# A change to a kernel

A Trainium2 kernel in raw Bass. Each change is traced through the code before it is run; then its result is given, and at the end why.

## The inputs

From the reference program:

~~~python
D_MODEL = 1024
BATCH = 1
SEQ = 256
DEPTH = 2
N_A = DEPTH // 2
N_B = DEPTH - N_A
HEAD_DIM = 64
CHUNK = 128
N_SG = 12
SG_WIDTH = N_SG * HEAD_DIM
DIL_PAIRS = ((128, 1), (512, 4), (2048, 16))
HEADS_PER_DIL = 4
N_DIL_HEADS = HEADS_PER_DIL * len(DIL_PAIRS)
DIL_Q_WIDTH = N_DIL_HEADS * HEAD_DIM
DIL_OUT_WIDTH = HEADS_PER_DIL * HEAD_DIM
N_MEM = 256
MEM_HEADS = 4
MEM_WIDTH = MEM_HEADS * HEAD_DIM
N_EXPERTS = 16
N_EXPERT_GROUPS = 4
EXPERTS_PER_GROUP = N_EXPERTS // N_EXPERT_GROUPS
TOP_K = 2
D_EXPERT = 1024
MOE_BLOCK = 128
ALPHA = (2 * DEPTH) ** 0.25
BETA = (8 * DEPTH) ** -0.25
LN_EPS = 1e-5
ATT_SCALE = 1.0 / math.sqrt(HEAD_DIM)
RET_HEADS = 8
RET_DK = 64
RET_DV = 128
RET_CHUNK = 128
RET_THETA = 10000.0
DSA_HEADS = 8
DSA_DIM = 64
ROT_DIM = DSA_DIM // 4
ROPE_THETA = 500000.0
IDX_HEADS = 4
IDX_DIM = 64
TOPK_MAX = 256
Q_BLOCK = 128
RWKV_HEADS = 8
RWKV_DIM = 64
DECAY_LORA = 64
AAA_LORA = 64
GATE_LORA = 128
RWKV_GN_EPS = 64e-5
D_FF = 2816
RMS_EPS = 1e-6
def setup_inputs(seed=0):
    out = dict(first_inputs(seed))
    for name, value in second_inputs(seed + 1).items():
        if name != "x":
            out[name + "_2"] = value
    return out
def setup_inputs(seed=0):
    import zlib
    import numpy as np
    out = dict(_drawn_inputs(seed))
    spreads = {}
    factors = {'sg_ln_g': 7.659,
     'sg_ln_b': 3.231,
     'norm_ffa_2': 2.7,
     'rwkv_w2_2': 8.0,
     'rwkv_a0_2': 2.848,
     'rwkv_k_k_2': 26.378,
     'rwkv_k_a_2': 5.21,
     'rwkv_ln_w_2': 16.819,
     'rwkv_ln_b_2': 23.986,
     'norm_ffb_2': 4.198,
     'norm_final_2': 22.842}
    for name, (base, spread) in spreads.items():
        noise = np.random.default_rng([zlib.crc32(name.encode()), seed]).standard_normal(out[name].shape)
        drawn = base * np.exp(spread * noise) if base else spread * noise
        out[name] = __import__('jax').numpy.asarray(drawn.astype(out[name].dtype))
    for name, factor in factors.items():
        out[name] = (out[name] * factor).astype(out[name].dtype)
    return out
~~~

## The kernel

This version passes the check below. Parts that the changes do not touch are left out, as marked.

~~~python
from contextlib import ExitStack
import math
import numpy as np
import concourse.bass as bass
from concourse import mybir
F32 = mybir.dt.float32
F32R = mybir.dt.float32r
I32 = mybir.dt.int32
ALU = mybir.AluOpType
ACT = mybir.ActivationFunctionType
AX = mybir.AxisListType
P = 128
D = 1024
KC = D // P
SEQ = 256
T = SEQ // P
LAYERS = 2
HD = 64
SG = 768
N_SG = SG // HD
DIL_HEADS, DIL_OUT = 12, 4
DILATIONS = (1, 4, 16)
DIL_WINDOW = 128
MEM_HEADS, MEM_W = 4, 256
EXPERTS, GROUPS = 16, 4
# ... lines 26 to 28 left out
RH, RDV = 8, 128
# ... lines 30 to 37 left out
SCALE = 1.0 / math.sqrt(HD)
# ... lines 39 to 42 left out
SLOTS = 8
RAW, HIGHS = 5, 3
EXPERT_SLOTS = 12
BANKS = 4
BLK = 256
# ... lines 48 to 59 left out
PV_STEP = P // LAYERS
# ... lines 61 to 76 left out
def constants():
# ... lines 78 to 93 left out
    two = {}
# ... lines 95 to 130 left out
class Counter:
    def __init__(self, semaphore, step=1, start=0):
        self.semaphore, self.step, self.n, self.base = semaphore, step, start, 0
    def value(self, n):
        v = n * self.step
        return v if isinstance(self.base, int) and self.base == 0 else self.base + v
    def next(self, k=1):
        self.n += k
        return self.value(self.n)
    def peek(self):
        return self.value(self.n + 1)
class Ring:
    def __init__(self, size):
        self.size, self.n, self.rounds = size, 0, 0
    def take(self):
        place, turn = self.n % self.size, self.n // self.size
        self.n += 1
        return place, turn
    def value(self, turn, step=1):
        v = turn * step
        return v if isinstance(self.rounds, int) and self.rounds == 0 else self.rounds * step + v
def build(nc, a, out, regions=("A", "moe0", "B", "moe1", "two"), layers_two=LAYERS):
    (c1_at, _), (c2_at, _) = constants()
    NC = max(max(v[1] for v in c1_at.values()), max(v[1] for v in c2_at.values()))
    with ExitStack() as ctx:
        def sb(name, shape, dt=F32):
            return ctx.enter_context(nc.sbuf_tensor(name, shape, dt))
        def sem(name):
            return ctx.enter_context(nc.semaphore(name))
# ... lines 160 to 165 left out
        X = sb("x_tok", [P, T, D])
        XT, XH = sb_twice("x_chan", [P, KC, SEQ])
# ... lines 168 to 170 left out
        ARENA = 21760
        W, W_parts = sb_twice("arena", [P, ARENA])
        ps = ctx.enter_context(nc.psum_tensor("psum", [P, 8, 512], F32))
        def view(at, *shape, of=W):
            size = int(np.prod(shape))
            assert at + size <= ARENA, (at, shape)
            v = of[:, at:at + size]
            if len(shape) == 2:
                v = v.rearrange("p (a b) -> p a b", b=shape[1])
            elif len(shape) == 3:
                v = v.rearrange("p (a b c) -> p a b c", b=shape[1], c=shape[2])
            elif len(shape) == 4:
                v = v.rearrange("p (a b c d) -> p a b c d", b=shape[1], c=shape[2], d=shape[3])
            return v
        class Layout:
            def __init__(self, at=0):
                self.at = at
            def __call__(self, *shape, of=W):
                v = view(self.at, *shape, of=of)
                self.at += int(np.prod(shape))
                return v
        def tab(at, name, *shape):
            lo, hi = at[name]
            v = C[:, lo:hi]
            if shape:
                v = v.rearrange("p (a b) -> p a b", b=shape[-1])
            return v
        ident = tab(c1_at, "ident")
        def stage_semaphores(tag, slots):
            return ([sem(f"piece_full{b}{tag}") for b in range(BANKS)],
                    [sem(f"piece_free{b}{tag}") for b in range(BANKS)],
                    [sem(f"slot_loaded{s}{tag}") for s in range(slots)],
# ... lines 203 to 209 stand in the diff
            nonlocal s_full, s_free, s_slot, s_acc_full, s_acc_free, s_used, s_v2p, s_a2p, s_v2a, s_a2v
            s_full, s_free, s_slot, s_acc_full, s_acc_free, s_used, s_v2p, s_a2p, s_v2a, s_a2v = semaphores
        s_aj = sem("sum_job_used")
        s_result = sem("result_in_x")
        s_nb = sem("passes_known")
        s_hi, s_split = sem("high_parts"), sem("weights_split")
        s_gates = sem("gates_full")
# ... lines 217 to 222 stand in the diff
        s_load = {n: sem(f"loaded_{n}") for n in
                  ("norms", "x", "mem", "tables1", "tables2", "ident", "sgw", "router", "brouter", "gb", "rows", "lora", "w0")}
        s_out = sem("stored")
        block = ctx.enter_context(nc.Block())
        class Engine:
            def __init__(self, eng, name):
                self.e, self.name = eng, name
                self.jobs, self.pieces = Ring(RING_OF["A"]), Ring(BANKS)
                self.next_high, self.in_high = 0, {}
                self.c = {k: Counter(s) for k, s in
                          (("acc", s_acc_full), ("accf", s_acc_free), ("v2p", s_v2p), ("a2p", s_a2p),
                           ("v2a", s_v2a), ("a2v", s_a2v), ("nb", s_nb), ("aj", s_aj),
                           ("hi", s_hi), ("split", s_split),
                           ("gates", s_gates), ("half", s_half), ("x", s_x), ("root", s_root_known), ("exp", s_exp))}
                for k, s in s_load.items():
                    self.c["l_" + k] = Counter(s, 16)
            def stage(self, name):
                use(SEMS[name])
                self.jobs, self.pieces = Ring(RING_OF[name]), Ring(BANKS)
                self.next_high, self.in_high = 0, {}
                for k in ("acc", "accf", "v2p", "a2p", "v2a", "a2v"):
# ... lines 244 to 297 left out
            def skip(self, k=1):
                self.pieces.n += k
            def take(self):
                return self.pieces.take()[0]
            def filled(self):
                return self.pieces.value((self.pieces.n - 1) // BANKS + 1)
            def emptied(self):
                return self.pieces.value((self.pieces.n - 1) // BANKS + 1)
            def read_out(self, n):
                return self.pieces.value(n // BANKS + 2)
        class Tensor(Engine):
            def pad(self):
                while self.pieces.n % BANKS:
                    b = self.take()
                    self.e.wait_ge(s_free[b], self.emptied())
# ... lines 313 to 315 left out
            def mm(self, *args, **kw):
                return nc.tensor.matmul(*args, **kw)
            def transposes(self, blocks):
                b = self.take()
                self.e.wait_ge(s_free[b], self.emptied())
                for lo, src, rows, cols in blocks:
                    last = nc.tensor.transpose(ps[0:cols, b, lo:lo + rows], src, ident[0:rows, 0:rows])
                last.then_inc(s_full[b], 1)
                return b
# ... lines 325 to 328 left out
            def gemm_tok(self, act, kc=KC, n=BLK, col=0, width=None, slot=None, first_inc=None):
                if slot is None:
                    slot = self.job()
                    self.e.wait_ge(s_slot[slot], self.landed())
                b = self.take()
                self.e.wait_ge(s_free[b], self.emptied())
                width = width or n
                w = ring[:, slot, :kc * width].rearrange("p (k n) -> p k n", n=width)
                for t in range(T):
                    for k in range(kc):
                        last = self.mm(ps[:, b, t * BLK:t * BLK + n], act[:, k, t * P:(t + 1) * P],
                                       w[:, k, col:col + n], start=(k == 0), stop=(k == kc - 1))
                        if first_inc and t == 0 and k == 0:
                            last.then_inc(first_inc, 1)
                last.then_inc(s_full[b], 1)
                return slot
            def gemm_chan(self, act, ready=None):
                slot = self.job()
                self.e.wait_ge(s_slot[slot], self.landed())
                b = self.take()
                self.e.wait_ge(s_free[b], self.emptied())
# ... lines 350 to 357 left out
        class Stream(Engine):
# ... lines 359 to 363 left out
            def wait_slot(self, held=()):
# ... lines 365 to 373 left out
            def load(self, src, n, width):
                s, r = self.jobs.take()
                self.wait_slot(() if self.before is None else (EXPERT_SLOTS - SLOTS + s,))
# ... lines 377 to 392 left out
        class Relay(Engine):
            def freed(self, jobs=1, pieces=1):
                for _ in range(pieces):
                    b, r = self.pieces.take()
                self.e.wait_ge(s_full[b], self.pieces.value(r + 1))
                self.jobs.n += jobs
                self.e.sem_inc(s_used, jobs)
            def pad(self):
# ... lines 401 to 403 left out
                if k:
                    b, r = (self.pieces.n - 1) % BANKS, (self.pieces.n - 1) // BANKS
                    self.e.wait_ge(s_full[b], self.pieces.value(r + 1))
# ... lines 407 to 411 left out
            def sync(self):
                self.e.drain()
# ... lines 414 to 423 left out
        small = sb("small", [P, 1152])
        tiny_at = [0]
        def tiny(*shape):
            size = int(np.prod(shape))
            lo = tiny_at[0]
            tiny_at[0] += size
            assert tiny_at[0] <= 1152
            r = small[:, lo:lo + size]
            if len(shape) == 2:
                r = r.rearrange("p (a b) -> p a b", b=shape[1])
            elif len(shape) == 3:
                r = r.rearrange("p (a b c) -> p a b c", b=shape[1], c=shape[2])
            return r
# ... lines 437 to 439 left out
        QM, MK0, MV0 = lay(2, SEQ), lay(2, SEQ), lay(T, MEM_W)
        PRB = lay(DIL_HEADS, T, SEQ)
        PTR = lay(2, T, SEQ)
        CAT, CAT_H = view(lay.at, KC, SEQ), lay(KC, SEQ, of=W_parts)
# ... lines 444 to 447 left out
        QT, KT, VV = lay(6, SEQ), lay(6, SEQ), lay(T, SG)
        SBUFF, BIAS = lay(2, T, SEQ), lay(2, T, SEQ)
        lay = Layout(after_mem)
        EXPERT_ROWS = [view(13568 + i * 2 * D, 2, D) for i in range(EXPERT_SLOTS - SLOTS)] + \
            [ring[:, i, :].rearrange("p (k n) -> p k n", n=D) for i in range(SLOTS)]
        FIRST_ROWS = [view(0, 2, D), view(8960, 2, D), view(11008, 2, D),
                      XT.rearrange("p c n -> p (c n)").rearrange("p (k n) -> p k n", n=D)]
        XG, PM, PG, PGT = lay(KC, P), lay(T, P), lay(T, P), lay(SEQ)
        SILU, HG, HT, YD = lay(2, 2 * BLK), lay(D), lay(KC, P), lay(D)
        LSUM, MX, NMX, RCP = (tiny(DIL_HEADS, T) for _ in range(4))
        ST, MVAR, RSTD = tiny(T, 12, 6)[:, :, 0:4, :], tiny(T, 2), tiny(T)
        EPS, LNEPS, READY = tiny(1), tiny(1), tiny(1)
        SGB = tiny(N_SG)
        NORMS = (("ln1_g", 0), ("ln1_b", 0), ("ln1_g", 1), ("ln1_b", 1), ("ln2_g", 0), ("ln2_b", 0))
        NORM_COLS = tiny(len(NORMS) * KC)
        NORM_ROWS = sb("norm_rows", [len(NORMS) * KC, P])
        TOP2, LOW2, BEST = tiny(T * GROUPS, 2), tiny(T * GROUPS, 2), tiny(T * GROUPS)
        SGBR = sb("sg_bias_rows", [N_SG, P])
        WR = sb("router_weights", [P, KC, EXPERTS])
        BR = tiny(EXPERTS)
        LG, PR, SEL, E01, GATES, POS, PSEL = (tiny(T, EXPERTS) for _ in range(7))
        GSUM, PAIR = tiny(T, 12), tiny(T, 4)
        WORK, WORK2, TOP = tiny(T, 24), tiny(T, 24), tiny(T, 8)
        CNT = tiny(8)
        POS2, GT2 = tiny(T, 2), tiny(T, 2)
        LSE, LW = tiny(DIL_HEADS, T), tiny(DIL_HEADS, T)
        LM, LS4 = tiny(DIL_OUT, T), tiny(DIL_OUT, T)
# ... lines 475 to 480 stand in the diff
            return ps[:, b, :].rearrange("p (t n) -> p t n", n=BLK)
        def rows_of(h):
            return slice((h % 2) * HD, (h % 2) * HD + HD)
        pe, v, s, g, sp = (Tensor(nc.tensor, "pe"), Lanes(nc.vector, "v"), Lanes(nc.scalar, "s"),
                           Relay(nc.gpsimd, "g"), Stream(nc.sync, "sp"))
        def norm_col(name, l):
            i = NORMS.index((name, l)) * KC
            return NORM_COLS[:, i:i + KC]
        def copy_channels(en, mine, dst, n_chunks, gain=None, bias=None):
            for i, c in enumerate(range(0, n_chunks, 2)):
# ... lines 491 to 496 left out
                for j in range(m):
                    src, o = ps[:, b, j * SEQ:(j + 1) * SEQ], dst[:, c + j, :]
                    if gain is not None:
                        if mine:
                            last = nc.vector.tensor_scalar(o, src, gain[:, c + j:c + j + 1], bias[:, c + j:c + j + 1],
                                                           ALU.mult, ALU.add)
                        else:
                            last = nc.scalar.activation(o, src, ACT.Identity, scale=gain[:, c + j:c + j + 1],
                                                        bias=bias[:, c + j:c + j + 1])
# ... lines 506 to 510 left out
        def pe_turn_tokens(src=H, ready=None):
            entry = pe.pieces.n
            banks = [pe.take() for _ in range(KC // 2)]
            for t in range(T):
                pe.e.wait_ge(ready or s_v2p, pe.c["x" if ready else "v2p"].next())
                for i, b in enumerate(banks):
                    if t == 0:
                        pe.e.wait_ge(s_free[b], pe.pieces.value((entry + i) // BANKS + 1))
# ... lines 519 to 525 left out
        def chunk_ready(entry, k):
            if k % 2 == 0:
                pe.e.wait_ge(s_free[(entry + k // 2) % BANKS], pe.read_out(entry + k // 2))
        def pe_scores(heads, q, k, first_inc=None):
            for h in heads:
                b = pe.take()
                pe.e.wait_ge(s_free[b], pe.emptied())
                for t in range(T):
                    last = pe.mm(ps[:, b, t * SEQ:(t + 1) * SEQ], q(h)[:, t * P:(t + 1) * P], k(h),
                                 start=True, stop=True)
                    if first_inc and h == heads[0] and t == 0:
                        last.then_inc(first_inc, 1)
                last.then_inc(s_full[b], 1)
        def v_scores(heads, probs, bias=None):
            for h in heads:
                b = v.take()
                v.e.wait_ge(s_full[b], v.filled())
                if bias is None:
                    nc.vector.tensor_reduce(MX[:, h, :], heads2(b), AX.X, ALU.max)
                    v.sync()
                    nc.vector.tensor_scalar(NMX[:, h, :], MX[:, h, :], -SCALE, None, ALU.mult).then_inc(s_v2a, 1)
                    continue
                more = bias(h)
                if h != heads[0] and h != heads[1]:
                    v.e.wait_ge(s_a2v, v.c["a2v"].next())
                i = heads.index(h) % 2
                nc.vector.scalar_tensor_tensor(BUF["scores"][:, i], heads2(b), SCALE, more, ALU.mult, ALU.add).then_inc(s_free[b], 1)
# ... lines 553 to 555 left out
                nc.vector.tensor_scalar(NMX[:, h, :], MX[:, h, :], -1.0, None, ALU.mult).then_inc(s_v2a, 1)
            if bias is not None:
                v.e.wait_ge(s_a2v, v.c["a2v"].next(2))
            else:
                for n in range(v.pieces.n - len(heads), v.pieces.n):
                    v.e.wait_ge(s_free[(n) % BANKS], v.read_out(n))
        def s_scores(heads, probs, bias=False):
            for h in heads:
                if bias:
                    s.skip()
                    s.e.wait_ge(s_v2a, s.c["v2a"].next())
                    i = heads.index(h) % 2
                    for t in range(T):
                        last = nc.scalar.activation(probs[:, h, t, :], BUF["scores"][:, i, t, :], ACT.Exp,
                                                    bias=NMX[:, h, t:t + 1], accum_out=LSUM[:, h, t:t + 1])
                    last.then_inc(s_a2v, 1)
                else:
                    b = s.take()
                    s.e.wait_ge(s_full[b], s.filled())
                    s.e.wait_ge(s_v2a, s.c["v2a"].next())
                    for t in range(T):
                        last = nc.scalar.activation(probs[:, h, t, :], ps[:, b, t * SEQ:(t + 1) * SEQ], ACT.Exp,
                                                    bias=NMX[:, h, t:t + 1], scale=SCALE,
                                                    accum_out=LSUM[:, h, t:t + 1])
                    last.then_inc(s_free[b], 1)
        def v_normalise(heads, probs, factor):
            v.sync()
            for h in heads:
                for t in range(T):
                    last = nc.vector.tensor_scalar(probs[:, h, t, :], probs[:, h, t, :],
                                                   factor[:, h, t:t + 1], None, ALU.mult)
                last.then_inc(s_v2p, 1)
        def pe_values(heads, probs, val, out_head, first, final, bank0=4):
            if first:
                pe.e.wait_ge(s_acc_free, pe.c["accf"].next())
# ... lines 591 to 594 left out
            def values(h, i, n):
                pe.e.wait_ge(s_free[(n) % BANKS], pe.read_out(n))
                o = out_head(h)
                at = ps[rows_of(o), bank0 + (o // 2) // 2, ((o // 2) % 2) * SEQ:((o // 2) % 2 + 1) * SEQ]
                for jt in range(T):
                    last = pe.mm(at, val(h, jt), BUF["ptr"][:, i % 2, jt, :], start=(jt == 0 and o not in done_in),
                                 stop=(jt == T - 1 and done_in.get(o, 0) == total[o] - 1))
                done_in[o] = done_in.get(o, 0) + 1
                return last
            held = None
            for i, h in enumerate(heads):
                pe.e.wait_ge(s_v2p, pe.c["v2p"].next())
# ... lines 607 to 610 left out
                held = (h, i, pe.pieces.n - 1)
            last = values(*held)
            if final:
                last.then_inc(s_acc_full, 1)
        def s_values(heads):
            for i, h in enumerate(heads):
                b = s.take()
                s.e.wait_ge(s_full[b], s.filled())
                nc.scalar.activation(BUF["ptr"][:, i % 2], heads2(b), ACT.Copy).then_inc(s_free[b], 1)
        def v_norm(buf, n, eps, gain=None, bias=None):
# ... lines 621 to 676 left out
        mem_q = lambda h: QM[rows_of(h), h // 2, :]
        def mem_k(l):
            return lambda h: MK[l][rows_of(h), h // 2, :]
        def mem_v(l):
            return lambda h, jt: MV[l][:, jt, h * HD:(h + 1) * HD]
        MH = list(range(MEM_HEADS))
        def copy_piece(en, dst):
            b = en.take()
            en.e.wait_ge(s_full[b], en.filled())
            if en is s:
                nc.scalar.activation(dst, heads2(b), ACT.Copy).then_inc(s_free[b], 1)
            else:
                nc.vector.tensor_copy(dst, heads2(b)).then_inc(s_free[b], 1)
        def v_take_acc(dst):
            v.e.wait_ge(s_acc_full, v.c["acc"].next())
            nc.vector.tensor_copy(dst, ps[:, 4, :].rearrange("p (c n) -> p c n", n=SEQ)).then_inc(s_acc_free, 1)
# ... lines 693 to 721 left out
        def pe_a():
# ... lines 723 to 728 left out
            entry = pe.pieces.n
# ... lines 730 to 734 left out
            q_piece = pe.pieces.n - 1
# ... lines 736 to 741 left out
            pe.e.wait_ge(s_free[(q_piece) % BANKS], pe.read_out(q_piece))
            pe_scores(MH, mem_q, mem_k(0))
            pe.e.wait_ge(s_v2p, pe.c["v2p"].next())
            for i in range(3):
                b = pe.take()
                pe.e.wait_ge(s_free[b], pe.emptied())
# ... lines 748 to 754 left out
            pe.e.wait_ge(s_v2p, pe.c["v2p"].next())
            pe.to_channels(UG, 6)
            for n in range(3):
                pe.e.wait_ge(s_free[(pe.pieces.n - 1 - n) % BANKS], pe.read_out(pe.pieces.n - 1 - n))
            pe.e.wait_ge(s_acc_free, pe.c["accf"].peek())
            for n in range(4):
                pe_tok((CAT_H, CAT_L), first_inc=None if n else s_room)
            pe.e.wait_ge(s_free[(pe.pieces.n - 1) % BANKS], pe.read_out(pe.pieces.n - 1))
        def s_a():
            s.e.dma_start(C[:, 0:P], a["tables1"][:, 0:P]).then_inc(s_load["ident"], 16)
            s.e.dma_start(H[:, :, :], a["mem"].rearrange("(t p) n -> p t n", p=P)).then_inc(s_load["mem"], 16)
            s.e.dma_start(X[:, :, :], a["x"].rearrange("(t p) n -> p t n", p=P)).then_inc(s_load["x"], 16)
# ... lines 767 to 775 left out
            for i in range(2 * SG // BLK):
# ... lines 777 to 779 left out
                nc.scalar.activation(UG[:, :, i * BLK:(i + 1) * BLK], heads2(b), ACT.Gelu).then_inc(s_free[b], 1)
# ... lines 781 to 797 left out
        def v_a():
# ... lines 799 to 845 left out
            v.e.wait_ge(s_acc_full, v.c["acc"].next())
# ... lines 847 to 849 left out
            nc.vector.tensor_tensor(CAT_L[:, 6:8, :], mem_out, f32(CAT_H[:, 6:8, :]), ALU.subtract).then_inc(s_acc_free, 1)
            v_low(CAT_L, CAT_H, None, 6)
            v_residual_and_stats(lambda i: i < 2 and v_part_low())
        def g_a():
            g.skip(4)
            g.freed()
            g.skip(4)
            for _ in range(1 + 7):
                g.freed()
            g.skip(4)
            g.freed()
            g.skip(4 + 3)
            g.freed()
            g.skip(4 + 3)
            for _ in range(4):
                g.freed()
        def sp_a():
# ... lines 867 to 869 left out
            sp.blocks(a["w_in_a"], 0, (RAW - 2) * BLK)
            sp.e.dma_start(C[:, P:a["tables1"].shape[1]], a["tables1"][:, P:]).then_inc(s_load["tables1"], 16)
            sp.e.dma_start(SGW[:, :, :], a["sg_w"].rearrange("g p q -> p g q")).then_inc(s_load["sgw"], 16)
            sp.e.dma_start(SGBR[:, :], a["sg_b"]).then_inc(s_load["sgw"], 16)
            sp.e.dma_start(WR[:, :, :], a["w_router"].rearrange("(k p) n -> p k n", p=P)).then_inc(s_load["router"], 16)
            sp.e.dma_start(BR[:, :], a["b_router"].partition_broadcast(P)).then_inc(s_load["brouter"], 16)
            for i, (name, l) in enumerate(NORMS):
                sp.e.dma_start(NORM_ROWS[i * KC:(i + 1) * KC, :], a[name][l:l + 1, :].rearrange("o (c p) -> (o c) p", p=P))\
                    .then_inc(s_load["norms"], 16)
            sp.blocks(a["w_in_a"], (RAW - 2) * BLK, 2 * SG + MEM_W)
# ... lines 880 to 927 stand in the diff
            v.stage("B")
# ... lines 929 to 948 stand in the diff
            v.sync()
            by = [LSE[:, d * 4:(d + 1) * 4, :] for d in range(3)]
            nc.vector.tensor_tensor(LM[:, :, :], by[0], by[1], ALU.max)
            v.sync()
            nc.vector.tensor_tensor(LM[:, :, :], LM[:, :, :], by[2], ALU.max)
            v.sync()
# ... lines 955 to 960 stand in the diff
            v.sync()
# ... lines 962 to 991 stand in the diff
            sp.stage("B")
            sp.blocks(a["w_in_b"], 0, DIL_HEADS * HD + MEM_W)
            sp.blocks(a["w_k_shared"], 0, SG)
            sp.blocks(a["w_v_shared"], 0, SG)
            for c in (0, 512):
                sp.load(a["w_out_b"][:, c:c + 512], 4, 512)
        def later_pairs(en):
            en.e.wait_ge(s_nb, en.c["nb"].next())
            more = en.e.value_load(NPASS[0:1, 0:1], min_val=0, max_val=SEQ // CAP - 1)
# ... lines 1001 to 1006 left out
        def pe_moe(l):
            pe.stage(f"moe{l}")
            entry = pe_turn_tokens(X)
# ... lines 1010 to 1012 left out
            pe.e.wait_ge(s_free[b], pe.emptied())
            for t in range(T):
                for k in range(KC):
                    if t == 0:
                        chunk_ready(entry, k)
# ... lines 1018 to 1020 left out
            pe.e.wait_ge(s_acc_free, pe.c["accf"].next())
# ... lines 1022 to 1025 left out
            pe.e.wait_ge(s_v2p, pe.c["v2p"].next())
            b = pe.take()
            pe.e.wait_ge(s_free[b], pe.emptied())
# ... lines 1029 to 1036 left out
            def two_pieces():
                opened = [pe.take() for _ in range(2)]
                for b in opened:
                    pe.e.wait_ge(s_free[b], pe.emptied())
                return opened
            def step(j, opened, act, first=None):
                rows = []
                for e in range(2):
                    if first is None:
                        slot = pe.job()
                        pe.e.wait_ge(s_slot[slot], pe.landed())
# ... lines 1048 to 1062 left out
            def gather(i):
                b = pe.take()
                pe.e.wait_ge(s_free[b], pe.emptied())
# ... lines 1066 to 1071 left out
            def read(piece):
                pe.e.wait_ge(s_free[piece % BANKS], pe.read_out(piece))
# ... lines 1074 to 1086 left out
            def down(last):
                up_piece = pe.pieces.n - 2
                pe.e.wait_ge(s_v2p, pe.c["v2p"].next())
                gathered = [] if last else [gather(0)]
                turned = []
# ... lines 1092 to 1111 left out
                if last:
                    for half in range(2):
                        read(down_piece + half)
                    for t in range(T):
                        scatter(t, 0)
                        scatter(t, 1).then_inc(s_acc_full, 1)
# ... lines 1118 to 1123 left out
            pe.e.wait_ge(s_v2p, pe.c["v2p"].next())
# ... lines 1125 to 1160 left out
        def v_moe(l):
# ... lines 1162 to 1190 left out
            of = SEL.rearrange("p t (g j) -> p (t g) j", g=GROUPS)
# ... lines 1192 to 1373 left out
        AH, AL, XL = (lay(n, SEQ, of=W_parts) for n in (D_FF // P, D_FF // P, KC))
# ... lines 1375 to 1382 left out
        RVT, RGT, QKT, STM, RO = lay(T, D), lay(T, D), lay(KC, SEQ), lay(4, 384), lay(T, D)
# ... lines 1384 to 1393 left out
        WR_, WK_, LR, WA, KKN, LWT, PI, IPI = (lay(4, SEQ), lay(4, SEQ), lay(2, SEQ), lay(4, SEQ), lay(4, SEQ),
# ... lines 1395 to 1397 left out
        VCM = lay(4, SEQ)
# ... lines 1399 to 1405 left out
        YO, SST = lay(4, SEQ), lay(4, HD)
# ... lines 1407 to 1411 left out
        lo = 8192 + (1 + 1 + 1 + 2 + 2 + 3) * 1024
        XTM = view(lo, 2 * WH, CH)
        def pv(name, n=None):
            lo = PV_AT[name]
# ... lines 1416 to 1424 left out
        def s_rate(t):
# ... lines 1426 to 1428 left out
            nc.scalar.activation(RSTD[:, t:t + 1], SS[:, t:t + 1], ACT.Sqrt, bias=EPS[:, :],
                                 scale=1.0 / D).then_inc(s_root_known, 1)
# ... lines 1431 to 1433 left out
        def f32(x):
            return x.bitcast(F32)
        def s_part_high(in_h=False):
            sl = s.job()
            buf, before = s.high(in_h)
            s.e.wait_ge(s_slot[sl], s.landed())
            if before:
                s.e.wait_ge(s_used, RAW + before)
            nc.scalar.activation(HIGH[buf], ring[:, sl, :], ACT.Copy).then_inc(s_hi, 1)
        def v_part_low(in_h=False):
            sl = v.job()
            buf, _ = v.high(in_h)
            v.e.wait_ge(s_hi, v.c["hi"].next())
            nc.vector.tensor_tensor(ring_parts[:, sl, :], ring[:, sl, :], f32(HIGH[buf]), ALU.subtract).then_inc(s_split, 1)
        def pe_parts(n, in_h=False):
            pe.e.wait_ge(s_split, pe.c["split"].next())
            sl = pe.job()
            buf, _ = pe.high(in_h)
            return [x.rearrange("p (k n) -> p k n", n=n) for x in (HIGH[buf], ring_parts[:, sl, :])]
# ... lines 1453 to 1461 left out
        def products(out, lhs, rhs, start, stop):
            pe.mm(out, lhs[0], rhs[0], start=start, stop=False)
            pe.mm(out, lhs[0], rhs[1], start=False, stop=False)
            return pe.mm(out, lhs[1], rhs[0], start=False, stop=stop)
        def pe_tok(act, entry=None, first_inc=None):
# ... lines 1467 to 1478 left out
        def pe_chan(act, entry=None):
            w = pe_parts(BLK)
            b = pe.take()
            pe.e.wait_ge(s_free[b], pe.emptied())
            for j in range(2):
                for k in range(KC):
                    if entry is not None and j == 0:
                        chunk_ready(entry, k)
                    last = products(ps[:, b, j * SEQ:(j + 1) * SEQ], [x[:, k, j * P:(j + 1) * P] for x in w],
                                    [x[:, k, :] for x in act], k == 0, k == KC - 1)
            last.then_inc(s_full[b], 1)
        def s_high(dst, gain, n_chunks=KC):
            for c in range(0, n_chunks, 2):
                b = s.take()
                s.e.wait_ge(s_full[b], s.filled())
                for j in range(2):
                    last = nc.scalar.activation(dst[:, c + j, :], ps[:, b, j * SEQ:(j + 1) * SEQ], ACT.Copy,
                                                scale=1.0 if gain is None else gain[:, c + j:c + j + 1])
                last.then_inc(s_a2v, 1)
        def v_low(dst, high, gain, n_chunks=KC):
# ... lines 1499 to 1512 left out
        def pe_ffn():
            entry = pe_turn_tokens(X, s_x)
            pe.e.wait_ge(s_acc_free, pe.c["accf"].next())
            done = [0]
# ... lines 1517 to 1567 left out
        def s_ffn(gain, ahead=None):
# ... lines 1569 to 1590 left out
        def v_ffn(gain, ahead=None):
# ... lines 1592 to 1594 left out
            for i in range(FF_STEPS):
# ... lines 1596 to 1599 left out
                banks = []
# ... lines 1601 to 1617 left out
                hi, lo = AH[:, 2 * i:2 * i + 2, :], AL[:, 2 * i:2 * i + 2, :]
# ... lines 1619 to 1657 left out
        def s_load_rows():
            at = 0
            for name, n in PV_ROWS.items():
                for l in range(LAYERS):
                    lo = l * PV_STEP + at
# ... lines 1663 to 1705 left out
        def pe_merge_sparse(n):
            pe_tok((XH, XLM))
            sparse_slot[0] = pe.gemm_tok(YTS, kc=4, col=(n % 2) * BLK, width=2 * BLK,
                                         slot=sparse_slot[0] if n % 2 else None)
# ... lines 1710 to 1932 left out
            def score(h):
                pe_scores([h], lambda h: DCT[rows_of(h), h // 2, :], dkey)
            def turned(h):
                pe.e.wait_ge(s_exp, pe.c["exp"].next())
                pe.transposes([(jt * SEQ + t * P, DPRB[:, h, t, jt * P:(jt + 1) * P], P, P)
                               for jt in range(T) for t in range(T)])
                return pe.pieces.n - 1
            def values(h, n):
                pe.e.wait_ge(s_free[n % BANKS], pe.read_out(n))
                for jt in range(T):
                    last = pe.mm(ps[rows_of(h), 4 + h // 4, (h // 2 % 2) * SEQ:(h // 2 % 2 + 1) * SEQ], DTV[:, jt, :],
                                 DPTR[:, h % 2, jt, :], start=(jt == 0), stop=(jt == T - 1))
                return last
# ... lines 1946 to 1964 left out
            def exponential(h):
                s.e.wait_ge(s_v2a, s.c["v2a"].next())
                for t in range(T):
                    last = nc.scalar.activation(DPRB[:, h, t, :], DSB[:, h % 2, t, :], ACT.Exp, bias=NMX[:, h, t:t + 1],
                                                accum_out=LSUM[:, h, t:t + 1])
                last.then_inc(s_exp, 1)
# ... lines 1971 to 2016 left out
            def softmax_head(h):
                b = v.take()
                v.e.wait_ge(s_full[b], v.filled())
                if h >= 2:
                    v.e.wait_ge(s_exp, v.c["exp"].next())
                nc.vector.scalar_tensor_tensor(DSB[:, h % 2], heads2(b), SCALE, MASK[:, :, :],
                                               ALU.mult, ALU.add).then_inc(s_free[b], 1)
                v.sync()
                nc.vector.tensor_reduce(MX[:, h, :], DSB[:, h % 2], AX.X, ALU.max)
                v.sync()
                nc.vector.tensor_scalar(NMX[:, h, :], MX[:, h, :], -1.0, None, ALU.mult).then_inc(s_v2a, 1)
# ... lines 2028 to 2719 left out
    (_, tables1), (_, tables2) = constants()
# ... lines 2721 to 2738 left out
~~~

## The check

Each version is built for the chip and then run in the instruction-level simulator with its race detector on. The run must end, and the outputs must be finite and agree with the reference within bounds. A version can fail by a data race, a semaphore race, a deadlock, NaN or inf, wrong values, a read of memory that it has not written, or a refusal by the build. The simulator fills memory that was never written with NaN and refuses most reads of bytes that still belong to an earlier tile.

## Change 1, to the kernel above

~~~diff
--- before.py
+++ after.py
@@ -203,7 +203,7 @@
                     sem("acc_full" + tag), sem("acc_free" + tag), sem("slots_used" + tag),
                     sem("vector_to_tensor" + tag), sem("scalar_to_tensor" + tag),
                     sem("vector_to_scalar" + tag), sem("scalar_to_vector" + tag))
-        RING_OF = {"A": RAW, "moe0": EXPERT_SLOTS, "B": SLOTS, "moe1": EXPERT_SLOTS, "two": RAW}
+        RING_OF = {"A": RAW, "moe0": EXPERT_SLOTS, "B": RAW, "moe1": EXPERT_SLOTS, "two": RAW}
         SEMS = {r: stage_semaphores("_" + r, slots) for r, slots in RING_OF.items()}
         s_full, s_free, s_slot, s_acc_full, s_acc_free, s_used, s_v2p, s_a2p, s_v2a, s_a2v = SEMS["A"]
         def use(semaphores):
@@ -217,6 +217,7 @@
         s_half = sem("expert_rows_used")
         s_x, s_root_known = sem("tokens_ready"), sem("token_roots")
         s_exp = sem("sparse_exponentials")
+        s_factors = sem("dilated_factors_known")
         s_room = sem("arena_free_for_experts")
         s_routed = sem("channels_read_by_router")
         s_first = [sem(f"first_rows_loaded{i}") for i in range(4)]
@@ -475,6 +476,12 @@
         NPASS = sb("n_passes", [1, 1], I32)
         ones_t = tab(c1_at, "ones")
         BUF = {"scores": SBUFF, "ptr": PTR}
+        B_X_L, B_CAT_L = view(0, KC, SEQ, of=W_parts), view(11776, 4, SEQ, of=W_parts)
+        DIL_P = view(5632, 4, T, SEQ)
+        DIL_BIAS = [view(lo, T, SEQ) for lo in (2560, 3072, *range(7680, 9728, 512), *range(18432, 21504, 512))]
+        DIL_RATES = view(7680, 3, 2 * SEQ)
+        DIL_FACTOR = tiny(T, DIL_HEADS)
+        B_Y = [SBUFF[:, 0], PTR[:, 0], SBUFF[:, 1], PTR[:, 1]]
         def flat(x):
             return x.rearrange("p a b -> p (a b)")
         def heads2(b):
@@ -880,48 +887,154 @@
             sp.blocks(a["w_mem_k"][1], 0, MEM_W)
             sp.blocks(a["w_mem_v"][1], 0, MEM_W)
             sp.blocks(a["w_out_a"], 0, D)
-        DHEADS = [d * DIL_OUT + o for o in range(DIL_OUT) for d in range(3)]
-        DTHIRDS = [DHEADS[i:i + 4] for i in range(0, DIL_HEADS, 4)]
         slopes = [float(2.0 ** (-8.0 * (h + 1) / DIL_HEADS)) for h in range(DIL_HEADS)]
+        v_block_at = {2: 1, 5: 2}
         def pe_b():
             pe.stage("B")
             pe_params()
             entry = pe_turn_tokens(X)
-            pe.gemm_chan(XT, lambda k: chunk_ready(entry, k))
-            for _ in range(6):
-                pe.gemm_chan(XT)
-            for n in range(4):
+            x = (XH, B_X_L)
+            pe_chan(x, entry)
+            for _ in range(4):
+                pe_chan(x)
+            q_piece = pe.pieces.n - 2
+            pe.e.wait_ge(s_free[q_piece % BANKS], pe.read_out(q_piece))
+            pe_scores(MH, mem_q, mem_k(1))
+            for _ in range(2):
+                pe_chan(x)
+            for n in range(2):
                 pe.e.wait_ge(s_free[(pe.pieces.n - 1 - n) % BANKS], pe.read_out(pe.pieces.n - 1 - n))
-            for heads in DTHIRDS:
-                pe_scores(heads, lambda h: QT[rows_of(h), h // 2, :], lambda h: KT[rows_of(h), h // 2, :])
-                pe.gemm_tok(XT)
-            pe_values(DHEADS, PRB, lambda h, jt: VV[:, jt, h * HD:(h + 1) * HD], lambda h: h % DIL_OUT, True, True)
-            pe_scores(MH, mem_q, mem_k(1), first_inc=s_room)
-            pe_values(MH, PRB, mem_v(1), lambda h: h, True, True)
-            pe.e.wait_ge(s_acc_free, pe.c["accf"].peek())
+            def score(h):
+                pe_scores([h], lambda h: QT[rows_of(h), h // 2, :], lambda h: KT[rows_of(h), h // 2, :])
+            def turned(h):
+                pe.e.wait_ge(s_exp, pe.c["exp"].next())
+                pe.transposes([(jt * SEQ + t * P, DIL_P[:, h % 4, t, jt * P:(jt + 1) * P], P, P)
+                               for jt in range(T) for t in range(T)])
+                return pe.pieces.n - 1
+            def values(h, n):
+                pe.e.wait_ge(s_free[n % BANKS], pe.read_out(n))
+                o = h % DIL_OUT
+                for jt in range(T):
+                    last = pe.mm(ps[rows_of(o), 4 + h // DIL_OUT, o // 2 * SEQ:(o // 2 + 1) * SEQ],
+                                 VV[:, jt, h * HD:(h + 1) * HD], PTR[:, h % 2, jt, :], start=(jt == 0), stop=(jt == T - 1))
+                return last
+            for h in range(3):
+                score(h)
+            pe_tok(x)
+            pe.e.wait_ge(s_acc_free, pe.c["accf"].next())
+            v_pieces = [pe.pieces.n - 1]
+            for h in range(DIL_HEADS):
+                n = turned(h)
+                if h:
+                    if (h - 1) % DIL_OUT == 0:
+                        done = v_pieces[(h - 1) // DIL_OUT]
+                        pe.e.wait_ge(s_free[done % BANKS], pe.read_out(done))
+                    values(h - 1, held)
+                held = n
+                if h + 3 < DIL_HEADS:
+                    score(h + 3)
+                if h in v_block_at:
+                    pe_tok(x)
+                    v_pieces.append(pe.pieces.n - 1)
+            values(DIL_HEADS - 1, held).then_inc(s_acc_full, 1)
+            pe_values(MH[:2], PRB, mem_v(1), lambda h: h, False, False, 7)
+            pe.e.wait_ge(s_factors, 1)
+            for d in range(3):
+                b = pe.take()
+                pe.e.wait_ge(s_free[b], pe.emptied())
+                for o in range(DIL_OUT):
+                    h = d * DIL_OUT + o
+                    for t in range(T):
+                        last = pe.mm(ps[rows_of(o), b, o // 2 * SEQ + t * P:o // 2 * SEQ + (t + 1) * P],
+                                     DIL_FACTOR[:, t, h:h + 1].broadcast_to([P, HD]), ident, start=True, stop=True)
+                        if d == 0 and o == 0 and t == 0:
+                            last.then_inc(s_room, 1)
+                last.then_inc(s_full[b], 1)
+            pe_values(MH[2:], PRB, mem_v(1), lambda h: h, False, True, 7)
+            pe.e.wait_ge(s_acc_free, pe.c["accf"].value(pe.c["accf"].n + 2))
             for i in range(2):
-                slot = None
+                w = pe_parts(2 * BLK)
                 for j in range(2):
-                    slot = pe.gemm_tok(CAT, kc=4, col=j * BLK, width=2 * BLK, slot=slot)
+                    b = pe.take()
+                    pe.e.wait_ge(s_free[b], pe.emptied())
+                    for t in range(T):
+                        for k in range(4):
+                            last = products(ps[:, b, t * BLK:(t + 1) * BLK],
+                                            [z[:, k, t * P:(t + 1) * P] for z in (CAT_H, B_CAT_L)],
+                                            [z[:, k, j * BLK:(j + 1) * BLK] for z in w], k == 0, k == 3)
+                    last.then_inc(s_full[b], 1)
         def s_b():
             s.stage("B")
             s.skip()
             s_root_table()
             s_stds()
-            copy_channels(s, 0, XT, KC, norm_col("ln2_g", 0), norm_col("ln2_b", 0))
-            for dst in [QT[:, 0:2], QT[:, 2:4], QT[:, 4:6], QM, KT[:, 0:2], KT[:, 2:4], KT[:, 4:6]]:
-                copy_piece(s, dst)
+            s_part_high()
+            gain, bias = norm_col("ln2_g", 0), norm_col("ln2_b", 0)
+            for i in (1, 0, 3, 2):
+                y = B_Y[i]
+                if i % 2:
+                    s.skip(2)
+                    b, full = (s.pieces.n - 1) % BANKS, s.filled()
+                    s.e.wait_ge(s_full[b], full)
+                    for j in range(2):
+                        c = 2 * i + j
+                        nc.scalar.activation(y[:, j, :], ps[:, b, j * SEQ:(j + 1) * SEQ], ACT.Identity,
+                                             scale=gain[:, c:c + 1], bias=bias[:, c:c + 1])
+                    s.sync()
+                else:
+                    s.e.wait_ge(s_v2a, s.c["v2a"].next())
+                    nc.scalar.activation(flat(XH[:, 2 * i:2 * i + 2, :]), flat(y), ACT.Copy).then_inc(s_a2v, 1)
+                    nc.scalar.activation(flat(XH[:, 2 * i + 2:2 * i + 4, :]), flat(B_Y[i + 1]), ACT.Copy).then_inc(s_a2v, 1)
+            s_part_high()
+            s_part_high()
+            copy_piece(s, QT[:, 0:2])
+            s_part_high()
+            copy_piece(s, QT[:, 2:4])
+            s_part_high()
+            copy_piece(s, QT[:, 4:6])
             s_load_gb(a["ln1_g"][1], a["ln1_b"][1], D)
-            for i, heads in enumerate(DTHIRDS):
-                s_scores(heads, PRB, True)
-                copy_piece(s, VV[:, :, i * BLK:(i + 1) * BLK])
+            s_part_high()
+            copy_piece(s, QM)
+            s_part_high()
+            copy_piece(s, KT[:, 0:2])
+            s_scores(MH, PRB)
+            s_part_high()
+            copy_piece(s, KT[:, 2:4])
+            s_part_high()
+            copy_piece(s, KT[:, 4:6])
+            s.skip(3)
+            def exponential(h):
+                s.e.wait_ge(s_v2a, s.c["v2a"].next())
+                for t in range(T):
+                    last = nc.scalar.activation(DIL_P[:, h % 4, t, :], SBUFF[:, h % 2, t, :], ACT.Exp, bias=NMX[:, h, t:t + 1],
+                                                accum_out=LSUM[:, h, t:t + 1])
+                last.then_inc(s_exp, 1)
+            exponential(0)
+            exponential(1)
+            copy_piece(s, VV[:, :, 0:BLK])
+            for h in range(DIL_HEADS):
+                if h + 2 < DIL_HEADS:
+                    exponential(h + 2)
+                b = s.take()
+                s.e.wait_ge(s_full[b], s.filled())
+                nc.scalar.activation(PTR[:, h % 2], heads2(b), ACT.Copy).then_inc(s_free[b], 1)
+                if h + 3 < DIL_HEADS:
+                    s.skip()
+                if h in v_block_at:
+                    i = v_block_at[h]
+                    copy_piece(s, VV[:, :, i * BLK:(i + 1) * BLK])
+                if h in (0, 3, 6):
+                    s_part_high()
             s.e.wait_ge(s_v2a, s.c["v2a"].next())
             nc.scalar.activation(LSE[:, :, :], LSUM[:, :, :], ACT.Ln).then_inc(s_a2v, 1)
             s.e.wait_ge(s_v2a, s.c["v2a"].next())
             nc.scalar.activation(LW[:, :, :], LSE[:, :, :], ACT.Exp).then_inc(s_a2v, 1)
-            s_values(DHEADS)
-            s_scores(MH, PRB)
-            s_values(MH)
+            s_values(MH[:2])
+            for d in range(3):
+                b = s.take()
+                s.e.wait_ge(s_full[b], s.filled())
+                nc.scalar.activation(DIL_RATES[:, d, :], ps[:, b, :], ACT.Copy).then_inc(s_free[b], 1)
+            s_values(MH[2:])
             s_root_table()
             s.skip(4)
         def v_b():
@@ -929,20 +1042,67 @@
             v_params()
             v_add_experts(0)
             v_hats()
-            copy_channels(v, 1, XT, KC, norm_col("ln2_g", 0), norm_col("ln2_b", 0))
+            v_part_low()
+            gain, bias = norm_col("ln2_g", 0), norm_col("ln2_b", 0)
+            banks = []
+            for i in range(KC // 2):
+                banks.append(v.take())
+                if i % 2 == 0:
+                    v.e.wait_ge(s_full[banks[i]], v.filled())
+                    for j in range(2):
+                        c = 2 * i + j
+                        last = nc.vector.tensor_scalar(B_Y[i][:, j, :], ps[:, banks[i], j * SEQ:(j + 1) * SEQ],
+                                                       gain[:, c:c + 1], bias[:, c:c + 1], ALU.mult, ALU.add)
+                    last.then_inc(s_v2a, 1)
+            for i in range(KC // 2):
+                v.e.wait_ge(s_a2v, v.c["a2v"].next())
+                nc.vector.tensor_tensor(flat(B_X_L[:, 2 * i:2 * i + 2, :]), flat(B_Y[i]),
+                                        flat(f32(XH[:, 2 * i:2 * i + 2, :])), ALU.subtract).then_inc(s_free[banks[i]], 1)
+            v_part_low()
+            v_part_low()
             v_gain_and_bias(6)
             v_gb_free()
-            v.skip(7)
             dist = tab(c1_at, "reldist", SEQ)
-            def bias(h):
-                i = DHEADS.index(h) % 2
-                nc.vector.scalar_tensor_tensor(BIAS[:, i], dist, slopes[h],
-                                               tab(c1_at, f"dil{DILATIONS[h // DIL_OUT]}", SEQ), ALU.mult, ALU.add)
-                v.sync()
-                return BIAS[:, i]
-            for heads in DTHIRDS:
-                v_scores(heads, PRB, bias)
+            def biases(heads):
+                for h in heads:
+                    nc.vector.scalar_tensor_tensor(DIL_BIAS[h], dist, slopes[h],
+                                                   tab(c1_at, f"dil{DILATIONS[h // DIL_OUT]}", SEQ), ALU.mult, ALU.add)
+            v_part_low()
+            biases(range(0, 6))
+            v_part_low()
+            biases(range(6, DIL_HEADS))
+            v_part_low()
+            v.skip(5)
+            v_scores(MH, PRB)
+            nc.vector.reciprocal(RCP[:, 0:4, :], LSUM[:, 0:4, :])
+            v_normalise(MH, PRB, RCP)
+            v_part_low()
+            v_part_low()
+            v.skip(2)
+            v_part_low()
+            def softmax_head(h):
+                b = v.take()
+                v.e.wait_ge(s_full[b], v.filled())
+                if h >= 2:
+                    v.e.wait_ge(s_exp, v.c["exp"].next())
+                nc.vector.scalar_tensor_tensor(SBUFF[:, h % 2], heads2(b), SCALE, DIL_BIAS[h],
+                                               ALU.mult, ALU.add).then_inc(s_free[b], 1)
+                v.sync()
+                nc.vector.tensor_reduce(MX[:, h, :], SBUFF[:, h % 2], AX.X, ALU.max)
+                v.sync()
+                nc.vector.tensor_scalar(NMX[:, h, :], MX[:, h, :], -1.0, None, ALU.mult).then_inc(s_v2a, 1)
+            for h in range(3):
+                softmax_head(h)
+            v.skip()
+            for h in range(DIL_HEADS):
                 v.skip()
+                if h + 3 < DIL_HEADS:
+                    softmax_head(h + 3)
+                if h in v_block_at:
+                    v.skip()
+                if h in (0, 3, 6):
+                    v_part_low()
+            v.e.wait_ge(s_exp, v.c["exp"].next(2))
             nc.vector.nop().then_inc(s_v2a, 1)
             v.e.wait_ge(s_a2v, v.c["a2v"].next())
             nc.vector.tensor_tensor(LSE[:, :, :], LSE[:, :, :], MX[:, 0:12, :], ALU.add)
@@ -955,6 +1115,7 @@
             for d in range(3):
                 last = nc.vector.tensor_tensor(by[d], by[d], LM[:, :, :], ALU.subtract)
             last.then_inc(s_v2a, 1)
+            nc.vector.reciprocal(RCP[:, :, :], LSUM[:, :, :])
             v.e.wait_ge(s_a2v, v.c["a2v"].next())
             w = [LW[:, d * 4:(d + 1) * 4, :] for d in range(3)]
             nc.vector.tensor_tensor(LS4[:, :, :], w[0], w[1], ALU.add)
@@ -962,30 +1123,49 @@
             nc.vector.tensor_tensor(LS4[:, :, :], LS4[:, :, :], w[2], ALU.add)
             v.sync()
             nc.vector.reciprocal(LS4[:, :, :], LS4[:, :, :])
-            nc.vector.reciprocal(RCP[:, :, :], LSUM[:, :, :])
             v.sync()
             for d in range(3):
                 nc.vector.tensor_tensor(w[d], w[d], LS4[:, :, :], ALU.mult)
             v.sync()
-            nc.vector.tensor_tensor(RCP[:, :, :], RCP[:, :, :], LW[:, :, :], ALU.mult)
-            v_normalise(DHEADS, PRB, RCP)
-            v.skip(DIL_HEADS)
-            v_take_acc(CAT[:, 0:2, :])
-            v_scores(MH, PRB)
-            nc.vector.reciprocal(RCP[:, 0:4, :], LSUM[:, 0:4, :])
-            v_normalise(MH, PRB, RCP)
-            v.skip(4)
-            v_take_acc(CAT[:, 2:4, :])
+            nc.vector.tensor_tensor(DIL_FACTOR.rearrange("p t h -> p h t"), RCP[:, :, :], LW[:, :, :],
+                                    ALU.mult).then_inc(s_factors, 1)
+            v.skip(2)
+            v.e.wait_ge(s_acc_full, v.c["acc"].next())
+            for d in range(3):
+                b = v.take()
+                v.e.wait_ge(s_free[b], v.read_out(v.pieces.n - 1))
+                nc.vector.tensor_tensor(DIL_RATES[:, d, :], DIL_RATES[:, d, :], ps[:, 4 + d, :], ALU.mult)
+            v.sync()
+            nc.vector.tensor_tensor(DIL_RATES[:, 0, :], DIL_RATES[:, 0, :], DIL_RATES[:, 1, :], ALU.add)
+            v.sync()
+            nc.vector.tensor_tensor(DIL_RATES[:, 0, :], DIL_RATES[:, 0, :], DIL_RATES[:, 2, :], ALU.add)
+            v.sync()
+            nc.vector.tensor_copy(flat(CAT_H[:, 0:2, :]), DIL_RATES[:, 0, :])
+            v.sync()
+            nc.vector.tensor_tensor(flat(B_CAT_L[:, 0:2, :]), DIL_RATES[:, 0, :], flat(f32(CAT_H[:, 0:2, :])),
+                                    ALU.subtract).then_inc(s_acc_free, 1)
+            v.skip(2)
+            v.e.wait_ge(s_acc_full, v.c["acc"].next())
+            nc.vector.tensor_copy(flat(CAT_H[:, 2:4, :]), ps[:, 7, :])
+            v.sync()
+            nc.vector.tensor_tensor(flat(B_CAT_L[:, 2:4, :]), ps[:, 7, :], flat(f32(CAT_H[:, 2:4, :])),
+                                    ALU.subtract).then_inc(s_acc_free, 1)
             v_residual_and_stats()
         def g_b():
             g.stage("B")
             g.skip(5)
-            for _ in range(7):
+            for _ in range(5):
                 g.freed()
-            for heads in DTHIRDS:
-                g.skip(len(heads))
+            g.skip(4)
+            for _ in range(2):
                 g.freed()
-            g.skip(DIL_HEADS + 2 * MEM_HEADS)
+            g.skip(3)
+            g.freed()
+            for h in range(DIL_HEADS):
+                g.skip(2 if h + 3 < DIL_HEADS else 1)
+                if h in v_block_at:
+                    g.freed()
+            g.skip(2 + 3 + 2)
             for _ in range(2):
                 g.freed(1, 2)
         def sp_b():
~~~

### Trace

1. Hunks in order.
 - `RING_OF["B"]` goes from SLOTS (8) to RAW (5).
 - A new semaphore `s_factors` appears.
 - New views: `B_X_L` (0..2048), `B_CAT_L` (11776..12800), `DIL_P` (5632..7680), twelve `DIL_BIAS` blocks, `DIL_RATES` (7680..9216), tiny `DIL_FACTOR` (24 words), `B_Y` over SBUFF and PTR.
 - `pe_b`: split products, memory scores moved early, a dilated head pipeline into banks 4..6, memory values in bank 7, factor broadcasts.
 - `s_b`, `v_b`, `g_b`: rewritten to match, with new counts for `s_exp`, `s_v2a` and `s_a2v`.

2. Do the arena views collide? The start of `lay` is left out. With QM at 2048, the printed sizes give MK0 2560, MV0 3072, PRB 3584..9728, PTR 9728..10752 and CAT from 10752. If QT follows CAT at 12800, KT is 14336, VV 15872, SBUFF 17408 and BIAS 18432. Every new constant then lands on a boundary: 2560 and 3072 are MK0 and MV0 (layer 0 only), 5632 is PRB head 4, 7680 is PRB head 8, 11776 is CAT chunk 4, 18432 is BIAS. Memory heads use PRB 0..3, below 5632. The last bias ends at 21504, under 21760. The fit is a deduction, since the base line and the place of MK1 and MV1 are unseen.

3. Does `tiny` overflow? Printed allocations sum to 813 words before the new 24, of 1152; later ones are left out. The total cannot be formed and growth is small.

4. Piece numbering: `s.skip()` and `g.skip(5)` imply one parameter piece, 0, then turns 1..4. PE: Q0..Q2 5..7, QM 8, K0 9, memory scores 10..13, K1 and K2 14, 15, heads 0..2 16..18, V0 19. The loop gives turned0 20, score3 21, turned1 22, score4 23, turned2 24, score5 25, V1 26, and ends at 42. Memory turns are 43, 44, factors 45..47, memory turns 48, 49, outputs 50..53.
 Vector: four takes 1..4, `v.skip(5)` 5..9, `v_scores` 10..13, skip 14, 15, softmax 16..18, skip 19, loop to 42, `v.skip(2)`, three takes 45..47, `v.skip(2)`. Equal.
 Scalar: `s.skip(2)` twice reaches pieces 2 and 4, which are i=1 and i=3; copies 5..9, scores 10..13, 14, 15, skip 16..18, V0, loop, 2+3+2, skip 4. Equal.
 GpSimd: 5, five freed, 4, two freed, 3, one freed, loop, 7, two pairs. Equal, with 5+2+1+2+2 = 12 jobs against 4+3+3+2 loads.
 `q_piece = pe.pieces.n - 2` is 10-2 = 8, QM, as needed.

5. Are high and low parts balanced? `s_part_high`: 1, then 2, 3, then after QT0 4, QT2 5, after the gain load 6, QM 7, scores 8, KT2 9, and h = 0, 3, 6 give 10..12. `v_part_low`: 1, 3, 4, 5, 6, 8, 9, then 12. PE consumes 5+2+1+2+2 = 12. With three high buffers, part n needs job n-3: part 7 needs QM, copied just before; part 8 needs K0; part 9 needs K1, whose piece 14 is copied just before; part 12 at h=6 needs V1, issued at h=2. No cycle there. The wait `RAW + before` fits a ring of five in B; who credits the first five is unseen.

6. Channel stage: is `B_Y` ordered? Vector writes B_Y[0] and B_Y[2], each with `.then_inc(s_v2a, 1)`; scalar writes B_Y[1], syncs, waits v2a, then copies chunks 0:2 and 2:4, each incrementing `s_a2v`. Then B_Y[3] and chunks 4:8 the same way. Vector waits four a2v counts and subtracts, and only that subtraction increments `s_free[banks[i]]`, after both readers. `chunk_ready` waits on it, so XH and B_X_L are complete for PE. Later PTR and SBUFF writes come behind PE work that follows these frees.

7. Memory softmax: `v_scores` waits the four `s_free` counts before reading LSUM, so exponentials and sums are done; `v_normalise` increments `s_v2p` four times, and `pe_values` takes two and two. NMX and LSUM of heads 0..3 are reused by `softmax_head` and `exponential` only after that.

8. Can the dilated pipeline race? DIL_P slot h%4: exponential(4) is issued in scalar's h=2 trip, after it waited for turned0 and turned1; exponential(11), at h=9, overwrites slot 3, and turned7 was waited at h=7. PTR h%2: scalar copies head h after `s_full` of turned(h); values(h-2) is issued before turned(h), and the Trainium skill's TensorE page says matmuls complete in program order. SBUFF h%2: softmax 2 waits `s_exp` 1, softmax 11 waits 10. The end, `next(2)`, is 12, which equals the increments, and PE also ends at 12, so later users start level.
 V blocks: head 0 waits V0; head 4, called at h=5, uses `v_pieces[1]`, appended at h=2; head 8 at h=9 uses the one from h=5. QT and K0 copies are covered by bank reuse waits (piece 13 waits 9); K1 and K2 by the loop over two.

9. Deadlock in that pipeline? turned0 needs exp 1 and softmax 0. Softmax 2 needs exp 1. Scalar's exp 2 needs softmax 2; its copy after that needs turned0. Score4 (23, bank 3) needs V0 copied, done before the loop. V1 (26, bank 2) needs turned1 copied, which follows exp 3, which needs softmax 3 on score3, already issued. `v_part_low` 10 waits for high 10, after turned0. In a middle trip, h=6, scalar wants softmax 8, vector did it at its h=5 from score8 issued in PE's h=5. At the last trips only turns remain. It progresses.

10. Factors and PSUM. Vector waits exp 12 before the Ln handshake, so all LSUM are ready; `DIL_FACTOR` follows a sync and increments `s_factors`, which PE awaits. The matmul with a repeated column against `ident` gives F[n] on 64 rows, at the same rows and columns as banks 4..6. Scalar copies each to DIL_RATES, and vector waits `s_free` at `read_out` before multiplying. That multiply has one PSUM input, as the Trainium skill's PSUM page requires. The bias blocks under DIL_RATES were last read before `s_factors`.
 Could a start flag spoil a result in bank 7? Starts clear bits, not data; heads 0, 1 finish before 2, 3 start in other columns. Vector reads 4..6 while PE writes 7 or a piece bank: different banks.

11. `s_acc_free`: first wait `next()` is 1, the final is n+2 = 3, with two vector increments replacing `v_take_acc` twice. The old waits were 1, 2, peek 3. `s_acc_full` still has two increments, each waited.

12. `s_room` now fires on the first factor matmul. VV, QT, KT have no later reader, and SBUFF and high biases were read before `s_factors`. CAT_H and B_CAT_L end at 12800, below 13568. Does moe1's loader wait for ring slots 5..7, now high parts? `wait_slot` is left out; A already passes from RAW into moe0 under the same form.

13. No printed line shows a fault. The riskiest new access is `DIL_P[:, h % 4]` overwritten by exponential(h+2), closed by scalar's wait on `s_full` of turned(h-2). What remains open is the unseen layout and the unseen slot wait into moe1. The expectation is a pass.

Verdict before the run: it passes the check (chance of passing: 77 in 100).

### Result

The version passed the check. It also gave the right result on a Trainium2 chip.

## Why change 1 passed

A near version failed with a data race:

~~~text
RaceCondition: Single-core race (core 0)
WRITE(small) without proper synchronization with prior op READ(small) which is PE instruction #2485, but this WRITE is only synchronized with PE instructions through #2468.
Prior Instruction I-2139 :  PE Matmult wait:S[piece_free1_B]>=12 out=[dt.float32@psum_set+512:[[4096, 64], [1, 128]]] in=[dt.float32@tables_set:[[4320, 128], [1, 128]], dt.float32@small_set+813:[[1152, 128], [0, 64]]] start_tensor_calc=True stop_tensor_calc=True tile_size=(128, 64) tile_position=(0, 0)  update:S[arena_free_for_experts]++1
[cut]
~~~

From that version to this one:

~~~diff
--- before.py
+++ after.py
@@ -218,4 +218,5 @@
         s_x, s_root_known = sem("tokens_ready"), sem("token_roots")
         s_exp = sem("sparse_exponentials")
+        s_factors = sem("dilated_factors_known")
         s_room = sem("arena_free_for_experts")
         s_routed = sem("channels_read_by_router")
@@ -938,5 +939,5 @@
             values(DIL_HEADS - 1, held).then_inc(s_acc_full, 1)
             pe_values(MH[:2], PRB, mem_v(1), lambda h: h, False, False, 7)
-            pe.e.wait_ge(s_v2p, pe.c["v2p"].next())
+            pe.e.wait_ge(s_factors, 1)
             for d in range(3):
                 b = pe.take()
@@ -1128,5 +1129,5 @@
             v.sync()
             nc.vector.tensor_tensor(DIL_FACTOR.rearrange("p t h -> p h t"), RCP[:, :, :], LW[:, :, :],
-                                    ALU.mult).then_inc(s_v2p, 1)
+                                    ALU.mult).then_inc(s_factors, 1)
             v.skip(2)
             v.e.wait_ge(s_acc_full, v.c["acc"].next())
~~~

The riskiest handoff is `DIL_FACTOR`, written by vector and read by PE as a matmul operand. It holds through `pe.e.wait_ge(s_factors, 1)` and one increment, on the `tensor_tensor` that writes `DIL_FACTOR`.

The near version put both on `s_v2p`. There `v_normalise(MH, PRB, RCP)` had already given four increments. `pe_values(MH[:2], ...)` consumes two, so, counting from these four, the next wait asked for a third, which memory head 2 had met long before. The factor's own increment was the fifth, so PE could read early.

The message fits. Its matmul reads `small_set+813`, where the printed `tiny` sizes place `DIL_FACTOR` (813 words precede it). It carries `arena_free_for_experts`, as the first factor matmul does, and its wait `piece_free1_B` at 12 fits piece 45 in bank 1. The unnamed WRITE is likely the factor `tensor_tensor`: it ran after the read, with PE known only through #2468.

The rule comes from the code and message: a counting semaphore orders a read only if the awaited count cannot be met without an increment made on or after the write. A single-purpose `s_factors` ensures it. The passing version was right on the chip; no chip run of the near one is shown, though its early read would be a hazard on silicon too.

The trace in hindsight. The forecast was right, and its reasons hold. Step 10 decided it ("increments `s_factors`, which PE awaits"), with step 7's count of four `s_v2p` increments taken two and two; it did not say why sharing `s_v2p` would fail. Recounted: 813 words, 12 jobs, 12 parts, pieces to 53. Step 2's layout, step 3's total and step 12's `wait_slot` rested on left-out lines. The pass supports the layout and slot handling in the simulated run and on the chip, without showing the lines. Step 13 named `DIL_P` riskiest; the near run points to `DIL_FACTOR`.

To carry over. When a new vector-to-PE handoff is placed between consumers of an existing counting semaphore, list its increments in program order and check that the awaited count can only be reached by the new writer; otherwise a higher count, one that includes the new writer's increment, or a separate semaphore serves.
